# A change to a kernel

A Trainium2 kernel in Tile for eight cores. Each change is traced through the code before it is run; then its result is given, and at the end why.

## The inputs

From the reference program:

~~~python
D_MODEL = 2048
BATCH = 1
SEQ = 512
DEPTH = 1
CHUNK = 64
LEFT_CHUNKS = 8
BAND = LEFT_CHUNKS + 1
N_HEADS = 16
HEAD_DIM = 64
ATTN_WIDTH = N_HEADS * HEAD_DIM
MAX_REL = 128
POOL_WINDOWS = (2, 4, 8, 16)
N_POOL_GROUPS = len(POOL_WINDOWS)
POOL_WIDTH = D_MODEL // 2
POOL_GROUP = POOL_WIDTH // N_POOL_GROUPS
IN_WIDTH = 3 * ATTN_WIDTH + POOL_WIDTH + 2 * D_MODEL
D_FF = ((8 * D_MODEL + 3 * 256 - 1) // (3 * 256)) * 256
EPS = 1e-6
NEG_INF = -1e30
kernel_name = "hybrid_chunk_attn_pool_gated_block"
_drawn_inputs = setup_float32
def setup_float32(seed: int = 0) -> dict:
    key = jax.random.key(0)
    ks = jax.random.split(key, 16)
    f32 = jnp.float32
    def nrm(k, shape, fan_in):
        return jax.random.normal(k, shape, f32) * (fan_in ** -0.5)
    def gain(k, shape):
        return 1.0 + 0.02 * jax.random.normal(k, shape, f32)
    return {
        "x": jax.random.normal(ks[0], (BATCH, SEQ, D_MODEL), f32),
        "norm_mix": gain(ks[1], (DEPTH, D_MODEL)),
        "w_in": nrm(ks[2], (DEPTH, D_MODEL, IN_WIDTH), D_MODEL),
        "rel_bias": 0.1 * jax.random.normal(ks[3], (DEPTH, N_HEADS, 2 * MAX_REL + 1), f32),
        "pool_w": nrm(ks[4], (DEPTH, N_POOL_GROUPS, POOL_GROUP, POOL_GROUP), POOL_GROUP),
        "pool_scale": gain(ks[5], (DEPTH, POOL_WIDTH)),
        "w_branch_a": nrm(ks[6], (DEPTH, ATTN_WIDTH, D_MODEL), ATTN_WIDTH),
        "w_branch_b": nrm(ks[7], (DEPTH, POOL_WIDTH, D_MODEL), POOL_WIDTH),
        "w_out": nrm(ks[8], (DEPTH, D_MODEL, D_MODEL), D_MODEL),
        "norm_ffn": gain(ks[9], (DEPTH, D_MODEL)),
        "w_gate_up": nrm(ks[10], (DEPTH, D_MODEL, 2 * D_FF), D_MODEL),
        "w_down": nrm(ks[11], (DEPTH, D_FF, D_MODEL), D_FF),
        "norm_final": gain(ks[12], (D_MODEL,)),
    }
def setup_float32(seed=0):
    import zlib
    import numpy as np
    out = dict(_drawn_inputs(seed))
    spreads = {}
    factors = {'norm_mix': 5.199,
     'rel_bias': 8.0,
     'pool_scale': 5.705,
     'norm_ffn': 14.193,
     'norm_final': 8.448}
    for name, (base, spread) in spreads.items():
        noise = np.random.default_rng([zlib.crc32(name.encode()), seed]).standard_normal(out[name].shape)
        drawn = base * np.exp(spread * noise) if base else spread * noise
        out[name] = __import__('jax').numpy.asarray(drawn.astype(out[name].dtype))
    for name, factor in factors.items():
        out[name] = (out[name] * factor).astype(out[name].dtype)
    return out
def setup_inputs():
    return {k: jnp.asarray(v).astype(jnp.bfloat16) for k, v in setup_float32(0).items()}
~~~

## The kernel

This version passes the check below.

~~~python
import math
from contextlib import ExitStack
import ml_dtypes
import numpy as np
import concourse.bass as bass
import concourse.tile as tile
from concourse import mybir
BF = mybir.dt.bfloat16
F32 = mybir.dt.float32
ACT = mybir.ActivationFunctionType
ALU = mybir.AluOpType
AX = mybir.AxisListType
ALL = ("core_a", "core_b", "hbm")
GROUPS = [list(range(8))]
D = 2048
S = 512
FF = 5632
FFC = 704
EPS = 1e-6
def input_shard_spec():
    return {
        "w_branch_a": (None, None, ALL),
        "w_branch_b": (None, None, ALL),
        "w_out": (None, None, ALL),
        "w_down": (None, None, ALL),
    }
def _consts():
    ident = np.eye(128)
    cb = np.concatenate([ident, np.fliplr(ident), 2.0 * ident, np.ones((128, 256))], axis=1).astype(ml_dtypes.bfloat16)
    cf = np.eye(128, dtype=np.float32)
    band = np.zeros((4, 128, 3, 128), np.float32)
    for g, w in enumerate((2, 4, 8, 16)):
        for t in range(128):
            n = min(t + 1, w)
            for s in range(max(0, t + 1 - w), t + 1):
                band[g, s, 0, t] += 1.0 / n
                band[g, s, 1, t] += 1.0 / w
            band[g, t, 0, t] -= 1.0
            band[g, t, 1, t] -= 1.0
            for s in range(t + 1 - w, 0):
                band[g, 128 + s, 2, t] += 1.0 / w
    return cb, cf, band.reshape(4 * 128, 384).astype(ml_dtypes.bfloat16)
def kernel(tc, ins, outs):
    nc = tc.nc
    cb_np, cf_np, band_np = _consts()
    cb_d = nc.inline_tensor(cb_np, name="c_bf")
    cf_d = nc.inline_tensor(cf_np, name="c_f32")
    band_d = nc.inline_tensor(band_np, name="c_band")
    x = ins["x"][0]
    w_in = ins["w_in"][0]
    rb = ins["rel_bias"][0]
    out = outs[0][0]
    pid = nc.partition_id(engines=[mybir.EngineType.SP])
    pida = nc.scalar.partition_id()
    es = ExitStack()
    with es:
        cp = es.enter_context(tc.sbuf_pool(name="cp", bufs=1))
        wp = es.enter_context(tc.sbuf_pool(name="wp", bufs=1))
        rp = es.enter_context(tc.sbuf_pool(name="rp", bufs=1))
        sp = es.enter_context(tc.sbuf_pool(name="sp", bufs=2))
        ps = es.enter_context(tc.psum_pool(name="ps", bufs=1))
        def mm_ps(nm="mm"):
            return ps.tile([128, 512], F32, tag="mm", bufs=6, name=nm)
        def tr_ps(nm="tr"):
            return ps.tile([128, 1024], BF, tag="tr", bufs=2, name=nm)
        cb = cp.tile([128, 640], BF, name="cb")
        identf_t = cp.tile([128, 128], F32, name="cf")
        identf = identf_t[:]
        ident = cb[:, 0:128]
        anti = cb[:, 128:256]
        ident2 = cb[:, 256:384]
        ones = cb[:, 384:640]
        wa = wp.tile([128, 8, 256], BF, name="wa")
        wc = wp.tile([128, 8, 256], BF, name="wc")
        wo = wp.tile([128, 16, 256], BF, name="wo")
        wgu = wp.tile([128, 16, 2 * FFC], BF, name="wgu")
        mall = [rp.tile([128, 8, 512], BF, name=f"mall{h}") for h in range(2)]
        xall = [rp.tile([128, 8, 516], BF, name=f"xall{h}") for h in range(2)]
        yall = xall
        ypay = [rp.tile([128, 512], BF, name=f"ypay{h}") for h in range(2)]
        mpay = [rp.tile([128, 512], BF, name=f"mpay{h}") for h in range(2)]
        xpay = [rp.tile([128, 516], BF, name=f"xpay{h}") for h in range(2)]
        Rb = cp.tile([128, 512], F32, name="Rb")
        R2b = cp.tile([128, 512], F32, name="R2b")
        rcol = cp.tile([128, 4], F32, name="rcol")
        tg = cp.tile([128, 2, 4, 256], BF, name="tg")
        x1 = [cp.tile([128, 2, 256], BF, name=f"x1_{h}") for h in range(2)]
        aT = [cp.tile([128, 6, 256], BF, name=f"aT{h}") for h in range(2)]
        gv = cp.tile([26, 128], BF, name="gv")
        gT = cp.tile([128, 26], F32, name="gT")
        gfin = cp.tile([128, 256], BF, name="gfin")
        gmix, psc, gffn = gT[:, 0:16], gT[:, 16:24], gT[:, 24:26]
        mhalf = cp.tile([128, 2], F32, name="mhalf")
        nc.gpsimd.memset(mhalf[:], -0.5)
        warm = cp.tile([128, 512], BF, name="warm")
        nc.vector.memset(warm[:], 1.0)
        s1 = es.enter_context(ExitStack())
        s1p = s1.enter_context(tc.sbuf_pool(name="s1p", bufs=1))
        xT = s1p.tile([128, 16, 512], BF, name="xT")
        win = s1p.tile([128, 16, 1024], BF, name="win")
        qk = s1p.tile([128, 2, 512], BF, name="qk")
        vu = s1p.tile([128, 4, 256], BF, name="vu")
        han = s1p.tile([128, 2, 3, 128], BF, name="han")
        band = s1p.tile([128, 3, 128], BF, name="band")
        pwT = s1p.tile([128, 4, 2, 256], BF, name="pwT")
        xo = s1p.tile([128, 4, 256], BF, name="xo")
        rbx = warm[0:2, :]
        cst = s1p.tile([128, 2], BF, name="cst")
        sqj = wc[:].rearrange("p k n -> p (k n)")
        xr = [s1p.tile([128, 2048], BF, name=f"xr{t}", tag="xr", bufs=3) for t in range(4)]
        pw = s1p.tile([128, 8, 256], BF, name="pw", tag="xr", bufs=3)
        wb = s1p.tile([128, 8, 256], BF, name="wb", tag="xr", bufs=3)
        dp = es.enter_context(tc.tile_pool(name="dp", bufs=1, space=bass.MemoryType.DRAM))
        rbd = dp.tile([2, 512], BF, name="rbd")
        ld = nc.sync.dma_start
        lda = nc.scalar.dma_start
        def wcols(k0, n, ks=slice(0, 16)):
            return w_in[128 * ks.start:128 * ks.stop, bass.ds(pid * n + k0, n)].rearrange("(k p) n -> p k n", p=128)
        lda(out=cb[:], in_=cb_d[:, :])
        ld(out=xr[0][:], in_=x[0:128, :])
        lda(out=gv[0:16, :], in_=ins["norm_mix"][0].rearrange("(k p) -> k p", p=128))
        lda(out=gv[16:24, :], in_=ins["pool_scale"][0].rearrange("(k p) -> k p", p=128))
        lda(out=gv[24:26, :], in_=ins["norm_ffn"][0, bass.ds(pida * 256, 256)].rearrange("(k p) -> k p", p=128))
        ld(out=xr[1][:], in_=x[128:256, :])
        for k in (0, 8):
            ld(out=win[:, k:k + 8, 512:768], in_=wcols(4096, 256, slice(k, k + 8)))
        lda(out=identf, in_=cf_d[:, :])
        ld(out=win[:, :, 768:1024], in_=wcols(6144, 256))
        for n, c0 in enumerate((0, 1024)):
            ld(out=win[:, :, n * 128:(n + 1) * 128], in_=wcols(c0, 128))
        lda(out=rbx[:, 0:257], in_=rb[bass.ds(pida * 2, 2), :])
        ld(out=xr[2][:], in_=x[256:384, :])
        ld(out=xr[3][:], in_=x[384:512, :])
        for n, c0 in enumerate((2048, 3072)):
            ld(out=win[:, :, 256 + n * 128:384 + n * 128], in_=wcols(c0, 128))
        ld(out=band[:], in_=band_d[bass.ds((pid // 2) * 128, 128), :].rearrange("p (a t) -> p a t", a=3))
        nc.vector.tensor_copy(rbx[:, 257:512], rbx[:, 256:257].to_broadcast([2, 255]))
        nc.vector.tensor_scalar(rbx, rbx, 8.0, None, op0=ALU.mult)
        lda(out=rbd[:], in_=rbx)
        for h in range(2):
            for m, off in enumerate((1, 129)):
                src = rbd[h:h + 1, off:off + 128]
                hsrc = bass.AP(tensor=src.tensor, offset=src.offset, ap=[[1, 128], [1, 128]])
                lda(out=han[:, h, m, :], in_=hsrc)
            src = rbd[h:h + 1, 256:257]
            lda(out=cst[:, h:h + 1], in_=bass.AP(tensor=src.tensor, offset=src.offset, ap=[[0, 128], [1, 1]]))
        ld(out=pw[:], in_=ins["pool_w"][0].rearrange("g (a p) e -> p (g a) e", p=128))
        ld(out=wb[:], in_=ins["w_branch_b"][0].rearrange("(k p) n -> p k n", p=128))
        ld(out=wa[:], in_=ins["w_branch_a"][0].rearrange("(k p) n -> p k n", p=128))
        ld(out=xo[:], in_=x[:, bass.ds(pid * 256, 256)].rearrange("(t p) n -> p t n", p=128))
        ld(out=wo[:], in_=ins["w_out"][0].rearrange("(k p) n -> p k n", p=128))
        wguv = ins["w_gate_up"][0]
        for c0, f0, n in ((0, 0, 704), (768, FF, 640), (704, FF + 640, 64)):
            for k in range(0, 16, 4):
                ld(out=wgu[:, k:k + 4, c0:c0 + n],
                   in_=wguv[k * 128:(k + 4) * 128, bass.ds(pid * FFC + f0, n)].rearrange("(k p) n -> p k n", p=128))
        src = ins["norm_final"][bass.ds(pid * 256, 256)]
        ld(out=gfin[:], in_=src.unsqueeze(0).to_broadcast([128, 256]))
        mm = nc.tensor.matmul
        def rstd(dst, ss):
            nc.vector.tensor_scalar(dst, ss, 1.0 / D, EPS, op0=ALU.mult, op1=ALU.add)
            nc.gpsimd.tensor_tensor(dst, dst, mhalf[:, 0:dst.shape[-1]], ALU.pow)
        def rows_bcast(dst, cols):
            p = mm_ps("rbc")
            for i, c in enumerate(cols):
                rx = sp.tile([128, 128], F32, name="rx")
                nc.vector.tensor_copy(rx[:], c.to_broadcast([128, 128]))
                mm(p[:, 128 * i:128 * (i + 1)], lhsT=rx[:], rhs=identf, start=True, stop=True)
            nc.vector.tensor_copy(dst, p[:, 0:256])
        def bc3(ap2, n):
            return ap2.unsqueeze(1).to_broadcast([128, n, ap2.shape[-1]])
        def warmup():
            p = mm_ps("warm")
            for _ in range(9):
                mm(p[:], lhsT=warm[:, 0:128], rhs=warm[:], start=True, stop=True)
        def gains():
            p = tr_ps("gtr")
            nc.tensor.transpose(p[:, 0:26], gv[:], ident[0:26, 0:26])
            nc.vector.tensor_copy(gT[:], p[:, 0:26])
        def xpose(t):
            for b in range(2):
                p = tr_ps("xtr")
                for j in range(8):
                    k = 8 * b + j
                    nc.tensor.transpose(p[:, 128 * j:128 * (j + 1)], xr[t][:, 128 * k:128 * (k + 1)], ident)
                g = gmix[:, 8 * b:8 * b + 5].unsqueeze(2).to_broadcast([128, 5, 128])
                nc.vector.tensor_tensor(xT[:, 8 * b:8 * b + 5, 128 * t:128 * (t + 1)],
                                        p[:, 0:640].rearrange("p (k t) -> p k t", k=5), g, ALU.mult)
                for j in range(5, 8):
                    k = 8 * b + j
                    nc.scalar.activation(xT[:, k, 128 * t:128 * (t + 1)], p[:, 128 * j:128 * j + 128], ACT.Copy,
                                         scale=gmix[:, k:k + 1])
            ss = sp.tile([128, 1], F32, name="ss")
            nc.scalar.activation(sqj, xr[t][:], ACT.Square, accum_out=ss[:])
            rstd(rcol[:, t:t + 1], ss[:])
        def rb_half(hf):
            rows_bcast(Rb[:, 256 * hf:256 * hf + 256], [rcol[:, 2 * hf + i:2 * hf + i + 1] for i in range(2)])
        def proj(p, hf, c0, m, ks=range(16)):
            tk = slice(256 * hf, 256 * hf + 256)
            for k in ks:
                mm(p[:, 256 * m:256 * m + 256], lhsT=win[:, k, c0 + 128 * m:c0 + 128 * m + 128], rhs=xT[:, k, tk],
                   start=(k == 0), stop=(k == 15))
        def qk_evac(p, hf):
            tk = slice(256 * hf, 256 * hf + 256)
            nc.vector.tensor_tensor(qk[:, :, tk], p[:].rearrange("p (m t) -> p m t", m=2), bc3(Rb[:, tk], 2), ALU.mult)
        def vu_mm(t):
            p = mm_ps("vup")
            for k in range(16):
                mm(p[:, 0:256], lhsT=xT[:, k, 128 * t:128 * t + 128], rhs=win[:, k, 256:512], start=(k == 0), stop=(k == 15))
            nc.scalar.activation(vu[:, t, :], p[:, 0:256], ACT.Copy, scale=rcol[:, t:t + 1])
        def gates_evac(p, hf, ab):
            tk = slice(256 * hf, 256 * hf + 256)
            z = sp.tile([128, 2, 256], F32, name="zg", tag="zf")
            nc.vector.tensor_tensor(z[:], p[:].rearrange("p (m t) -> p m t", m=2), bc3(Rb[:, tk], 2), ALU.mult)
            nc.scalar.activation(tg[:, hf, 2 * ab:2 * ab + 2, :], z[:], ACT.Tanh, scale=0.5)
        def gates(hf, ab):
            p = mm_ps("gp")
            for m in range(2):
                proj(p, hf, 512 + 256 * ab, m)
            gates_evac(p, hf, ab)
        Ps, PTs = {}, {}
        def scores(t):
            P = Ps[t] = s1p.tile([128, 2, 512], BF, name="P", bufs=2)
            nk = 128 * (t + 1)
            sps = []
            for h in range(2):
                s = mm_ps("sp")
                sps.append(s)
                hp = slice(64 * h, 64 * h + 64)
                mm(s[:, 0:nk], lhsT=qk[hp, 0, 128 * t:128 * t + 128], rhs=qk[hp, 1, 0:nk], start=True, stop=False)
            for h in range(2):
                s = sps[h]
                if t >= 2:
                    mm(s[:, 0:nk - 256], lhsT=han[:, h, 2, :], rhs=ones[:, 0:nk - 256], start=False, stop=False)
                if t >= 1:
                    mm(s[:, nk - 256:nk - 128], lhsT=han[:, h, 1, :], rhs=anti, start=False, stop=False)
                mm(s[:, nk - 128:nk], lhsT=han[:, h, 0, :], rhs=anti, start=False, stop=True)
                mx = sp.tile([128, 1], F32, name="mx")
                nc.vector.tensor_reduce(mx[:], s[:, 0:nk], AX.X, ALU.max)
                nb = sp.tile([128, 1], F32, name="nb")
                nc.vector.tensor_scalar(nb[:], mx[:], -0.125, None, op0=ALU.mult)
                sm = sp.tile([128, 1], F32, name="sm")
                nc.scalar.activation(P[:, h, 0:nk], s[:, 0:nk], ACT.Exp, bias=nb[:], scale=0.125, accum_out=sm[:])
                rs = sp.tile([128, 1], F32, name="rs")
                nc.vector.reciprocal(rs[:], sm[:])
                nc.vector.tensor_scalar(P[:, h, 0:nk], P[:, h, 0:nk], rs[:], None, op0=ALU.mult)
        def ptrans(t):
            P = Ps[t]
            nk = 128 * (t + 1)
            pt = tr_ps("ptr")
            for h in range(2):
                for j in range(t + 1):
                    nc.tensor.transpose(pt[:, 512 * h + 128 * j:512 * h + 128 * j + 128], P[:, h, 128 * j:128 * j + 128], ident)
            PT = PTs[t] = s1p.tile([128, 2, 512], BF, name="PT", bufs=2)
            nc.vector.tensor_copy(PT[:, :, 0:nk], pt[:].rearrange("p (h k) -> p h k", h=2)[:, :, 0:nk])
        def pv(yp, t):
            PT = PTs[t]
            c0 = 128 * (t % 2)
            for h in range(2):
                for j in range(t + 1):
                    mm(yp[64 * h:64 * h + 64, c0:c0 + 128], lhsT=vu[:, j, 64 * h:64 * h + 64],
                       rhs=PT[:, h, 128 * j:128 * j + 128], start=(j == 0), stop=(j == t))
            mm(yp[:, 256 + c0:256 + c0 + 128], lhsT=vu[:, t, 128:256], rhs=band[:, 0 if t == 0 else 1, :],
               start=True, stop=(t == 0))
            if t >= 1:
                mm(yp[:, 256 + c0:256 + c0 + 128], lhsT=vu[:, t - 1, 128:256], rhs=band[:, 2, :], start=False, stop=True)
        def y_evac(yp, hf):
            nc.scalar.activation(ypay[hf][:], yp[:], ACT.Copy)
        def fold_tr(g):
            p = tr_ps("pwtr")
            for a in range(2):
                for e in range(2):
                    nc.tensor.transpose(p[:, 256 * e + 128 * a:256 * e + 128 * a + 128], pw[:, 2 * g + a, 128 * e:128 * e + 128], ident)
            sc = psc[:, 2 * g:2 * g + 2].unsqueeze(2).to_broadcast([128, 2, 256])
            nc.vector.tensor_tensor(pwT[:, g], p[:, 0:512].rearrange("p (e c) -> p e c", e=2), sc, ALU.mult)
        def fold_mm(g):
            p = mm_ps("wcp")
            for a in range(2):
                for e in range(2):
                    mm(p[:, 256 * a:256 * a + 256], lhsT=pwT[:, g, e, 128 * a:128 * a + 128],
                       rhs=wb[:, 2 * g + e, :], start=(e == 0), stop=(e == 1))
            nc.scalar.activation(wc[:, 2 * g:2 * g + 2, :], p[:].rearrange("p (a n) -> p a n", a=2), ACT.Copy)
        def merge(hf):
            pa, pb = mm_ps("pa"), mm_ps("pb")
            for m in range(2):
                for k in range(8):
                    mm(pa[:, 256 * m:256 * m + 256], lhsT=wa[:, k, 128 * m:128 * m + 128],
                       rhs=yall[hf][:, k, 0:256], start=(k == 0), stop=(k == 7))
                for k in range(8):
                    mm(pb[:, 256 * m:256 * m + 256], lhsT=wc[:, k, 128 * m:128 * m + 128],
                       rhs=yall[hf][:, k, 256:512], start=(k == 0), stop=(k == 7))
                c = slice(256 * m, 256 * m + 256)
                t1 = sp.tile([128, 256], F32, name="t1", tag="zf")
                t2 = sp.tile([128, 256], F32, name="t2", tag="zf")
                nc.vector.scalar_tensor_tensor(t1[:], tg[:, hf, m, :], 1.0, pa[:, c], op0=ALU.add, op1=ALU.mult)
                nc.vector.scalar_tensor_tensor(t2[:], tg[:, hf, 2 + m, :], 1.0, pb[:, c], op0=ALU.add, op1=ALU.mult)
                nc.vector.tensor_tensor(mpay[hf][:, c], t1[:], t2[:], ALU.add)
        def wout(hf):
            p = mm_ps("op")
            sq = sp.tile([128, 2, 256], BF, name="sq1", bufs=1)
            for m in range(2):
                c = slice(256 * m, 256 * m + 256)
                for k in range(16):
                    mm(p[:, c], lhsT=wo[:, k, 128 * m:128 * m + 128],
                       rhs=mall[hf][:, k // 2, 256 * (k % 2):256 * (k % 2) + 256], start=(k == 0), stop=False)
                for i in range(2):
                    mm(p[:, 256 * m + 128 * i:256 * m + 128 * i + 128], lhsT=xo[:, 2 * hf + i, 128 * m:128 * m + 128], rhs=ident2,
                       start=False, stop=(i == 1))
                nc.scalar.activation(sq[:, m, :], p[:, c], ACT.Square, scale=0.5)
                nc.vector.tensor_scalar(xpay[hf][:, c], p[:, c], 0.5, gffn[:, m:m + 1], op0=ALU.mult, op1=ALU.mult)
                nc.vector.tensor_scalar(x1[hf][:, m, :], p[:, c], 0.5, None, op0=ALU.mult)
            return sq
        def x_stats(hf, sq):
            p = mm_ps("ssp")
            for i in range(2):
                for m in range(2):
                    mm(p[:, i:i + 1], lhsT=sq[:, m, 128 * i:128 * i + 128], rhs=ones[:, 0:1], start=(m == 0), stop=(m == 1))
            nc.vector.tensor_copy(xpay[hf][:, 512:514], p[:, 0:2])
            nc.vector.tensor_tensor(xpay[hf][:, 514:516], p[:, 0:2], xpay[hf][:, 512:514], ALU.subtract)
        def ffn_rows(hf):
            ss = sp.tile([128, 2], F32, name="ss2")
            nc.vector.tensor_reduce(ss[:], xall[hf][:, :, 512:516].rearrange("p r (l t) -> p t r l", l=2), AX.XY, ALU.add)
            r2 = sp.tile([128, 2], F32, name="r2")
            rstd(r2[:], ss[:])
            rows_bcast(R2b[:, 256 * hf:256 * hf + 256], [r2[:, i:i + 1] for i in range(2)])
        def gu_mm(hf, p, c, c0):
            for k in range(16):
                mm(p[:, c:c + 256], lhsT=wgu[:, k, c0:c0 + 128], rhs=xall[hf][:, k // 2, 256 * (k % 2):256 * (k % 2) + 256],
                   start=(k == 0), stop=(k == 15))
        def gu_last(hf, mid=None):
            tk = slice(256 * hf, 256 * hf + 256)
            p = mm_ps("gup")
            gu_mm(hf, p, 0, 640)
            if mid:
                mid()
            z = sp.tile([128, 256], F32, name="zf5", tag="zf")
            nc.vector.tensor_tensor(z[:], p[:, 0:256], R2b[:, tk], ALU.mult)
            s = sp.tile([128, 256], F32, name="sf5", tag="sf")
            nc.scalar.activation(s[64:128, :], z[0:64, :], ACT.Silu)
            nc.vector.tensor_tensor(aT[hf][64:128, 5, :], s[64:128, :], z[64:128, :], ALU.mult)
        def gu_tile(hf, j):
            tk = slice(256 * hf, 256 * hf + 256)
            p = mm_ps("gup")
            for gu in range(2):
                gu_mm(hf, p, 256 * gu, gu * 768 + 128 * j)
            z = sp.tile([128, 2, 256], F32, name="zf")
            nc.vector.tensor_tensor(z[:], p[:].rearrange("p (m t) -> p m t", m=2), bc3(R2b[:, tk], 2), ALU.mult)
            s = sp.tile([128, 256], F32, name="sf")
            nc.scalar.activation(s[:], z[:, 0, :], ACT.Silu)
            nc.vector.tensor_tensor(aT[hf][:, j, :], s[:], z[:, 1, :], ALU.mult)
        with tc.collective(replica_groups=GROUPS, sems=6,
                           shared_outs=[b[:] for b in (*mall, *xall)]) as cc:
            def bcast(i, dst, src, whole):
                inc = cc.remote_dma_broadcast_einops(dst, src, remote_sem=cc.sems[i], repeat="R p f -> S p R f")
                cc.wait_inc(cc.sems[i], inc, acquire=[whole])
            with tc.manual_schedule(engines={mybir.EngineType.PE}):
                warmup()
                gains()
                xpose(0)
                xpose(1)
                gp = [mm_ps("gp") for m in range(2)]
                for k in (0, 8):
                    for m in range(2):
                        proj(gp[m], 0, 512, m, range(k, k + 8))
                rb_half(0)
                for m in range(2):
                    z = sp.tile([128, 256], F32, name="zg0", tag="zf")
                    nc.vector.tensor_tensor(z[:], gp[m][:, 256 * m:256 * m + 256], Rb[:, 0:256], ALU.mult)
                    nc.scalar.activation(tg[:, 0, m, :], z[:], ACT.Tanh, scale=0.5)
                gates(0, 1)
                p = mm_ps("qkp")
                for m in range(2):
                    proj(p, 0, 0, m)
                qk_evac(p, 0)
                for h in range(2):
                    nc.vector.tensor_scalar(han[:, h, 2, :], cst[:, h:h + 1].to_broadcast([128, 128]), 1.0 / 128, None, op0=ALU.mult)
                    nc.vector.memset(han[0:64, h, 0, 0:64], -1e30)
                xpose(2)
                xpose(3)
                scores(0)
                p = mm_ps("qkp")
                proj(p, 1, 0, 0)
                rb_half(1)
                scores(1)
                proj(p, 1, 0, 1)
                qk_evac(p, 1)
                vu_mm(0)
                ptrans(0)
                ptrans(1)
                vu_mm(1)
                yp = mm_ps("yp")
                pv(yp, 0)
                pv(yp, 1)
                y_evac(yp, 0)
                bcast(0, yall[0][:, :, 0:512], ypay[0][:], yall[0][:])
                vu_mm(2)
                vu_mm(3)
                for g in range(4):
                    fold_tr(g)
                    if g >= 2:
                        fold_mm(g - 2)
                scores(2)
                fold_mm(2)
                fold_mm(3)
                scores(3)
                merge(0)
                bcast(2, mall[0][:], mpay[0][:], mall[0][:])
                ptrans(2)
                ptrans(3)
                yp = mm_ps("yp")
                pv(yp, 2)
                pv(yp, 3)
                y_evac(yp, 1)
                bcast(1, yall[1][:, :, 0:512], ypay[1][:], yall[1][:])
                gates(1, 0)
                sq = wout(0)
                p = mm_ps("gp")
                proj(p, 1, 768, 0)
                x_stats(0, sq)
                bcast(4, xall[0][:], xpay[0][:], xall[0][:])
                proj(p, 1, 768, 1)
                gates_evac(p, 1, 1)
                merge(1)
                bcast(3, mall[1][:], mpay[1][:], mall[1][:])
                gu_last(0, lambda: ffn_rows(0))
                gu_tile(0, 0)
                sq = wout(1)
                s1.close()
                s2p = es.enter_context(tc.sbuf_pool(name="s2p", bufs=1, reuse_waits="tile"))
                wdn = s2p.tile([128, 44, 256], BF, name="wdn")
                wdv = ins["w_down"][0]
                wd5 = wdv.rearrange("(c r) n -> r c n", c=8)
                for j in range(5):
                    ld(out=wdn[:, 8 * j:8 * j + 8, :], in_=wd5[128 * j:128 * j + 128, :, :])
                for e in range(2):
                    ld(out=wdn[64 * e:64 * e + 64, 40:44, :], in_=wd5[640:704, e::2, :])
                actall = [s2p.tile([128, 8, 1280], BF, name=f"actall{h}") for h in range(2)]
                hx = [s2p.tile([128, 8, 256], BF, name=f"hx{h}") for h in range(2)]
                xfp = [s2p.tile([128, 258], BF, name=f"xfp{t}") for t in range(4)]
                xf = [xall[t // 2][:, :, 258 * (t % 2):258 * (t % 2) + 258] for t in range(4)]
                gu_tile(0, 1)
                x_stats(1, sq)
                bcast(5, xall[1][:], xpay[1][:], xall[1][:])
        def down(t):
            hf, i = t // 2, t % 2
            p = mm_ps("dn")
            tk = slice(128 * i, 128 * i + 128)
            for j in range(6):
                for c in range(8 if j < 5 else 4):
                    if j < 5:
                        lt = actall[hf][:, c, 256 * j + 128 * i:256 * j + 128 * i + 128]
                    else:
                        lt = hx[hf][:, 2 * c, tk]
                    mm(p[:, 0:256], lhsT=lt, rhs=wdn[:, 8 * j + c, :], start=(j == 0 and c == 0), stop=(j == 5 and c == 3))
                if j == 0:
                    for m in range(2):
                        mm(p[:, 128 * m:128 * m + 128], lhsT=x1[hf][:, m, tk], rhs=ident, start=False, stop=False)
            ss = sp.tile([128, 1], F32, name="ssf")
            sj = sp.tile([128, 256], BF, name="sqf")
            nc.scalar.activation(sj[:], p[:, 0:256], ACT.Square, accum_out=ss[:])
            nc.vector.tensor_tensor(xfp[t][:, 0:256], p[:, 0:256], gfin[:], ALU.mult)
            nc.vector.tensor_copy(xfp[t][:, 256:257], ss[:])
            nc.vector.tensor_tensor(xfp[t][:, 257:258], ss[:], xfp[t][:, 256:257], ALU.subtract)
        with tc.collective(replica_groups=GROUPS, sems=8,
                           shared_outs=[b[:] for b in (*actall, *hx, *xall)]) as cc:
            def send_act(hf, i):
                return cc.remote_dma_broadcast_einops(actall[hf][:, :, 512 * i:min(512 * i + 512, 1280)],
                                                      aT[hf][:, 2 * i:min(2 * i + 2, 5), :].rearrange("p j t -> p (j t)"),
                                                      remote_sem=cc.sems[hf], repeat="R p f -> S p R f")
            def send_last(hf):
                inc = cc.remote_dma_broadcast_einops(hx[hf][0:64, :, :], aT[hf][64:128, 5, :], remote_sem=cc.sems[2 + hf],
                                                     repeat="R p f -> S p R f")
                cc.wait_inc(cc.sems[2 + hf], inc, acquire=[hx[hf][:]])
                ld(out=hx[hf][64:128, 0::2, :], in_=hx[hf][0:64, 1::2, :])
            def finish(t):
                inc = cc.remote_dma_broadcast_einops(xf[t], xfp[t][:], remote_sem=cc.sems[4 + t], repeat="R p f -> S p R f")
                cc.wait_inc(cc.sems[4 + t], inc, acquire=[xf[t]])
                ss = sp.tile([128, 1], F32, name="ssg")
                nc.vector.tensor_reduce(ss[:], xf[t][:, :, 256:258], AX.XY, ALU.add)
                r = sp.tile([128, 1], F32, name="rf")
                rstd(r[:], ss[:])
                o = mall[t % 2][:].rearrange("p r n -> p (r n)")[:, 2048 * (t // 2):2048 * (t // 2) + 2048].rearrange("p (r n) -> p r n", r=8)
                nc.vector.tensor_scalar(o, xf[t][:, :, 0:256], r[:], None, op0=ALU.mult)
                ld(out=out[128 * t:128 * t + 128, :], in_=o.rearrange("p r n -> p (r n)"))
            with tc.manual_schedule(engines={mybir.EngineType.PE}):
                send_last(0)
                inc = send_act(0, 0)
                for j in (2, 3):
                    gu_tile(0, j)
                inc += send_act(0, 1)
                gu_tile(0, 4)
                inc += send_act(0, 2)
                cc.wait_inc(cc.sems[0], inc, acquire=[actall[0][:]])
                gu_last(1, lambda: ffn_rows(1))
                send_last(1)
                inc = 0
                for i in range(3):
                    for j in range(2 * i, min(2 * i + 2, 5)):
                        gu_tile(1, j)
                    inc += send_act(1, i)
                cc.wait_inc(cc.sems[1], inc, acquire=[actall[1][:]])
                for t in range(4):
                    down(t)
                    finish(t)
~~~

## The check

Each version is built for the chip and then run in the instruction-level simulator with its race detector on. The run must end, and the outputs must be finite and agree with the reference within bounds. A version can fail by a data race, a semaphore race, a deadlock, NaN or inf, wrong values, a read of memory that it has not written, or a refusal by the build. The simulator fills memory that was never written with NaN and refuses most reads of bytes that still belong to an earlier tile. Tile gives a tile its slot at its first write; tiles of one tag take their slots in the order in which the code first writes them, while other ready work may be reordered; a deadlock over slots is found when the kernel is built.

## Change 1, to the kernel above

~~~diff
--- before.py
+++ after.py
@@ -51,7 +51,6 @@
     rb = ins["rel_bias"][0]
     out = outs[0][0]
     pid = nc.partition_id(engines=[mybir.EngineType.SP])
-    pida = nc.scalar.partition_id()
     es = ExitStack()
     with es:
         cp = es.enter_context(tc.sbuf_pool(name="cp", bufs=1))
@@ -74,7 +73,7 @@
         wc = wp.tile([128, 8, 256], BF, name="wc")
         wo = wp.tile([128, 16, 256], BF, name="wo")
         wgu = wp.tile([128, 16, 2 * FFC], BF, name="wgu")
-        mall = [rp.tile([128, 8, 512], BF, name=f"mall{h}") for h in range(2)]
+        mall = [rp.tile([128, 8, 516], BF, name=f"mall{h}") for h in range(2)]
         xall = [rp.tile([128, 8, 516], BF, name=f"xall{h}") for h in range(2)]
         yall = xall
         ypay = [rp.tile([128, 512], BF, name=f"ypay{h}") for h in range(2)]
@@ -86,7 +85,8 @@
         tg = cp.tile([128, 2, 4, 256], BF, name="tg")
         x1 = [cp.tile([128, 2, 256], BF, name=f"x1_{h}") for h in range(2)]
         aT = [cp.tile([128, 6, 256], BF, name=f"aT{h}") for h in range(2)]
-        gv = cp.tile([26, 128], BF, name="gv")
+        gv = cp.tile([16, 128], BF, name="gv")
+        gv2 = cp.tile([10, 128], BF, name="gv2")
         gT = cp.tile([128, 26], F32, name="gT")
         gfin = cp.tile([128, 256], BF, name="gfin")
         gmix, psc, gffn = gT[:, 0:16], gT[:, 16:24], gT[:, 24:26]
@@ -100,12 +100,12 @@
         win = s1p.tile([128, 16, 1024], BF, name="win")
         qk = s1p.tile([128, 2, 512], BF, name="qk")
         vu = s1p.tile([128, 4, 256], BF, name="vu")
-        han = s1p.tile([128, 2, 3, 128], BF, name="han")
+        han = s1p.tile([128, 2, 2, 128], BF, name="han")
         band = s1p.tile([128, 3, 128], BF, name="band")
         pwT = s1p.tile([128, 4, 2, 256], BF, name="pwT")
-        xo = s1p.tile([128, 4, 256], BF, name="xo")
+        xo = cp.tile([128, 4, 256], BF, name="xo")
         rbx = warm[0:2, :]
-        cst = s1p.tile([128, 2], BF, name="cst")
+        rfar = s1p.tile([2, 1], F32, name="rfar")
         sqj = wc[:].rearrange("p k n -> p (k n)")
         xr = [s1p.tile([128, 2048], BF, name=f"xr{t}", tag="xr", bufs=3) for t in range(4)]
         pw = s1p.tile([128, 8, 256], BF, name="pw", tag="xr", bufs=3)
@@ -118,9 +118,7 @@
             return w_in[128 * ks.start:128 * ks.stop, bass.ds(pid * n + k0, n)].rearrange("(k p) n -> p k n", p=128)
         lda(out=cb[:], in_=cb_d[:, :])
         ld(out=xr[0][:], in_=x[0:128, :])
-        lda(out=gv[0:16, :], in_=ins["norm_mix"][0].rearrange("(k p) -> k p", p=128))
-        lda(out=gv[16:24, :], in_=ins["pool_scale"][0].rearrange("(k p) -> k p", p=128))
-        lda(out=gv[24:26, :], in_=ins["norm_ffn"][0, bass.ds(pida * 256, 256)].rearrange("(k p) -> k p", p=128))
+        lda(out=gv[:], in_=ins["norm_mix"][0].rearrange("(k p) -> k p", p=128))
         ld(out=xr[1][:], in_=x[128:256, :])
         for k in (0, 8):
             ld(out=win[:, k:k + 8, 512:768], in_=wcols(4096, 256, slice(k, k + 8)))
@@ -128,34 +126,37 @@
         ld(out=win[:, :, 768:1024], in_=wcols(6144, 256))
         for n, c0 in enumerate((0, 1024)):
             ld(out=win[:, :, n * 128:(n + 1) * 128], in_=wcols(c0, 128))
-        lda(out=rbx[:, 0:257], in_=rb[bass.ds(pida * 2, 2), :])
         ld(out=xr[2][:], in_=x[256:384, :])
         ld(out=xr[3][:], in_=x[384:512, :])
-        for n, c0 in enumerate((2048, 3072)):
-            ld(out=win[:, :, 256 + n * 128:384 + n * 128], in_=wcols(c0, 128))
-        ld(out=band[:], in_=band_d[bass.ds((pid // 2) * 128, 128), :].rearrange("p (a t) -> p a t", a=3))
-        nc.vector.tensor_copy(rbx[:, 257:512], rbx[:, 256:257].to_broadcast([2, 255]))
-        nc.vector.tensor_scalar(rbx, rbx, 8.0, None, op0=ALU.mult)
-        lda(out=rbd[:], in_=rbx)
-        for h in range(2):
-            for m, off in enumerate((1, 129)):
-                src = rbd[h:h + 1, off:off + 128]
-                hsrc = bass.AP(tensor=src.tensor, offset=src.offset, ap=[[1, 128], [1, 128]])
-                lda(out=han[:, h, m, :], in_=hsrc)
-            src = rbd[h:h + 1, 256:257]
-            lda(out=cst[:, h:h + 1], in_=bass.AP(tensor=src.tensor, offset=src.offset, ap=[[0, 128], [1, 1]]))
-        ld(out=pw[:], in_=ins["pool_w"][0].rearrange("g (a p) e -> p (g a) e", p=128))
-        ld(out=wb[:], in_=ins["w_branch_b"][0].rearrange("(k p) n -> p k n", p=128))
-        ld(out=wa[:], in_=ins["w_branch_a"][0].rearrange("(k p) n -> p k n", p=128))
-        ld(out=xo[:], in_=x[:, bass.ds(pid * 256, 256)].rearrange("(t p) n -> p t n", p=128))
-        ld(out=wo[:], in_=ins["w_out"][0].rearrange("(k p) n -> p k n", p=128))
+        def loads_mid():
+            ld(out=rbx[:, 0:257], in_=rb[bass.ds(pid * 2, 2), :])
+            for n, c0 in enumerate((2048, 3072)):
+                ld(out=win[:, :, 256 + n * 128:384 + n * 128], in_=wcols(c0, 128))
+            ld(out=band[:], in_=band_d[bass.ds((pid // 2) * 128, 128), :].rearrange("p (a t) -> p a t", a=3))
+            nc.vector.tensor_copy(rfar[:], rbx[:, 256:257])
+            nc.vector.tensor_scalar(rbx[:, 0:257], rbx[:, 0:257], rfar[:], 8.0, op0=ALU.subtract, op1=ALU.mult)
+            nc.vector.memset(rbx[:, 257:512], 0.0)
+            ld(out=rbd[:], in_=rbx)
+            ld(out=pw[:], in_=ins["pool_w"][0].rearrange("g (a p) e -> p (g a) e", p=128))
+            src = rbd[0:1, 1:129]
+            for h in range(2):
+                ld(out=han[:, h], in_=bass.AP(tensor=src.tensor, offset=src.offset + 512 * h, ap=[[1, 128], [128, 2], [1, 128]]))
+            ld(out=gv2[0:8, :], in_=ins["pool_scale"][0].rearrange("(k p) -> k p", p=128))
+            ld(out=gv2[8:10, :], in_=ins["norm_ffn"][0, bass.ds(pid * 256, 256)].rearrange("(k p) -> k p", p=128))
+            ld(out=wa[:], in_=ins["w_branch_a"][0].rearrange("(k p) n -> p k n", p=128))
+            ld(out=wb[:], in_=ins["w_branch_b"][0].rearrange("(k p) n -> p k n", p=128))
+            ld(out=xo[:], in_=x[:, bass.ds(pid * 256, 256)].rearrange("(t p) n -> p t n", p=128))
+            ld(out=wo[:], in_=ins["w_out"][0].rearrange("(k p) n -> p k n", p=128))
         wguv = ins["w_gate_up"][0]
-        for c0, f0, n in ((0, 0, 704), (768, FF, 640), (704, FF + 640, 64)):
-            for k in range(0, 16, 4):
-                ld(out=wgu[:, k:k + 4, c0:c0 + n],
-                   in_=wguv[k * 128:(k + 4) * 128, bass.ds(pid * FFC + f0, n)].rearrange("(k p) n -> p k n", p=128))
-        src = ins["norm_final"][bass.ds(pid * 256, 256)]
-        ld(out=gfin[:], in_=src.unsqueeze(0).to_broadcast([128, 256]))
+        def load_gu(pieces, gate=False):
+            for n, (c0, f0, w, k0, k1) in enumerate(pieces):
+                if gate and n == 0:
+                    nc.gpsimd.memset(wgu[0:1, k0:k0 + 1, c0:c0 + 1], 0.0)
+                ld(out=wgu[:, k0:k1, c0:c0 + w],
+                   in_=wguv[k0 * 128:k1 * 128, bass.ds(pid * FFC + f0, w)].rearrange("(k p) n -> p k n", p=128))
+        GA = [(0, 0, 704, k, k + 4) for k in range(0, 16, 4)]
+        UP = [(768, FF, 640, k, k + 4) for k in range(0, 16, 4)]
+        UL = [(704, FF + 640, 64, 0, 16)]
         mm = nc.tensor.matmul
         def rstd(dst, ss):
             nc.vector.tensor_scalar(dst, ss, 1.0 / D, EPS, op0=ALU.mult, op1=ALU.add)
@@ -173,10 +174,11 @@
             p = mm_ps("warm")
             for _ in range(9):
                 mm(p[:], lhsT=warm[:, 0:128], rhs=warm[:], start=True, stop=True)
-        def gains():
+        def gains(c0, gv):
+            n = gv.shape[0]
             p = tr_ps("gtr")
-            nc.tensor.transpose(p[:, 0:26], gv[:], ident[0:26, 0:26])
-            nc.vector.tensor_copy(gT[:], p[:, 0:26])
+            nc.tensor.transpose(p[:, 0:n], gv[:], ident[0:n, 0:n])
+            nc.vector.tensor_copy(gT[:, c0:c0 + n], p[:, 0:n])
         def xpose(t):
             for b in range(2):
                 p = tr_ps("xtr")
@@ -230,8 +232,6 @@
                 mm(s[:, 0:nk], lhsT=qk[hp, 0, 128 * t:128 * t + 128], rhs=qk[hp, 1, 0:nk], start=True, stop=False)
             for h in range(2):
                 s = sps[h]
-                if t >= 2:
-                    mm(s[:, 0:nk - 256], lhsT=han[:, h, 2, :], rhs=ones[:, 0:nk - 256], start=False, stop=False)
                 if t >= 1:
                     mm(s[:, nk - 256:nk - 128], lhsT=han[:, h, 1, :], rhs=anti, start=False, stop=False)
                 mm(s[:, nk - 128:nk], lhsT=han[:, h, 0, :], rhs=anti, start=False, stop=True)
@@ -296,19 +296,19 @@
                 nc.vector.scalar_tensor_tensor(t2[:], tg[:, hf, 2 + m, :], 1.0, pb[:, c], op0=ALU.add, op1=ALU.mult)
                 nc.vector.tensor_tensor(mpay[hf][:, c], t1[:], t2[:], ALU.add)
         def wout(hf):
-            p = mm_ps("op")
             sq = sp.tile([128, 2, 256], BF, name="sq1", bufs=1)
             for m in range(2):
+                p = mm_ps("op")
                 c = slice(256 * m, 256 * m + 256)
                 for k in range(16):
-                    mm(p[:, c], lhsT=wo[:, k, 128 * m:128 * m + 128],
+                    mm(p[:, 0:256], lhsT=wo[:, k, 128 * m:128 * m + 128],
                        rhs=mall[hf][:, k // 2, 256 * (k % 2):256 * (k % 2) + 256], start=(k == 0), stop=False)
                 for i in range(2):
-                    mm(p[:, 256 * m + 128 * i:256 * m + 128 * i + 128], lhsT=xo[:, 2 * hf + i, 128 * m:128 * m + 128], rhs=ident2,
+                    mm(p[:, 128 * i:128 * i + 128], lhsT=xo[:, 2 * hf + i, 128 * m:128 * m + 128], rhs=ident2,
                        start=False, stop=(i == 1))
-                nc.scalar.activation(sq[:, m, :], p[:, c], ACT.Square, scale=0.5)
-                nc.vector.tensor_scalar(xpay[hf][:, c], p[:, c], 0.5, gffn[:, m:m + 1], op0=ALU.mult, op1=ALU.mult)
-                nc.vector.tensor_scalar(x1[hf][:, m, :], p[:, c], 0.5, None, op0=ALU.mult)
+                nc.scalar.activation(sq[:, m, :], p[:, 0:256], ACT.Square, scale=0.5)
+                nc.vector.tensor_scalar(xpay[hf][:, c], p[:, 0:256], 0.5, gffn[:, m:m + 1], op0=ALU.mult, op1=ALU.mult)
+                nc.vector.tensor_scalar(x1[hf][:, m, :], p[:, 0:256], 0.5, None, op0=ALU.mult)
             return sq
         def x_stats(hf, sq):
             p = mm_ps("ssp")
@@ -353,9 +353,10 @@
             def bcast(i, dst, src, whole):
                 inc = cc.remote_dma_broadcast_einops(dst, src, remote_sem=cc.sems[i], repeat="R p f -> S p R f")
                 cc.wait_inc(cc.sems[i], inc, acquire=[whole])
-            with tc.manual_schedule(engines={mybir.EngineType.PE}):
+            with tc.manual_schedule(engines={mybir.EngineType.PE, mybir.EngineType.Pool}):
                 warmup()
-                gains()
+                loads_mid()
+                gains(0, gv)
                 xpose(0)
                 xpose(1)
                 gp = [mm_ps("gp") for m in range(2)]
@@ -373,7 +374,6 @@
                     proj(p, 0, 0, m)
                 qk_evac(p, 0)
                 for h in range(2):
-                    nc.vector.tensor_scalar(han[:, h, 2, :], cst[:, h:h + 1].to_broadcast([128, 128]), 1.0 / 128, None, op0=ALU.mult)
                     nc.vector.memset(han[0:64, h, 0, 0:64], -1e30)
                 xpose(2)
                 xpose(3)
@@ -393,8 +393,10 @@
                 pv(yp, 1)
                 y_evac(yp, 0)
                 bcast(0, yall[0][:, :, 0:512], ypay[0][:], yall[0][:])
+                load_gu(UL + GA + UP[:1], gate=True)
                 vu_mm(2)
                 vu_mm(3)
+                gains(16, gv2)
                 for g in range(4):
                     fold_tr(g)
                     if g >= 2:
@@ -404,7 +406,7 @@
                 fold_mm(3)
                 scores(3)
                 merge(0)
-                bcast(2, mall[0][:], mpay[0][:], mall[0][:])
+                bcast(2, mall[0][:, :, 0:512], mpay[0][:], mall[0][:])
                 ptrans(2)
                 ptrans(3)
                 yp = mm_ps("yp")
@@ -412,6 +414,8 @@
                 pv(yp, 3)
                 y_evac(yp, 1)
                 bcast(1, yall[1][:, :, 0:512], ypay[1][:], yall[1][:])
+                load_gu(UP[1:], gate=True)
+                ld(out=gfin[:], in_=ins["norm_final"][bass.ds(pid * 256, 256)].unsqueeze(0).to_broadcast([128, 256]))
                 gates(1, 0)
                 sq = wout(0)
                 p = mm_ps("gp")
@@ -421,23 +425,24 @@
                 proj(p, 1, 768, 1)
                 gates_evac(p, 1, 1)
                 merge(1)
-                bcast(3, mall[1][:], mpay[1][:], mall[1][:])
-                gu_last(0, lambda: ffn_rows(0))
-                gu_tile(0, 0)
-                sq = wout(1)
+                bcast(3, mall[1][:, :, 0:512], mpay[1][:], mall[1][:])
                 s1.close()
                 s2p = es.enter_context(tc.sbuf_pool(name="s2p", bufs=1, reuse_waits="tile"))
                 wdn = s2p.tile([128, 44, 256], BF, name="wdn")
+                actall = [s2p.tile([128, 8, 1280], BF, name=f"actall{h}") for h in range(2)]
+                hx = [s2p.tile([128, 8, 256], BF, name=f"hx{h}") for h in range(2)]
+                xfp = [s2p.tile([128, 258], BF, name=f"xfp{t}") for t in range(4)]
+                xf = [mall[t // 2][:, :, 258 * (t % 2):258 * (t % 2) + 258] for t in range(4)]
+                nc.gpsimd.memset(wdn[0:1, 0:1, 0:1], 0.0)
                 wdv = ins["w_down"][0]
                 wd5 = wdv.rearrange("(c r) n -> r c n", c=8)
                 for j in range(5):
                     ld(out=wdn[:, 8 * j:8 * j + 8, :], in_=wd5[128 * j:128 * j + 128, :, :])
                 for e in range(2):
                     ld(out=wdn[64 * e:64 * e + 64, 40:44, :], in_=wd5[640:704, e::2, :])
-                actall = [s2p.tile([128, 8, 1280], BF, name=f"actall{h}") for h in range(2)]
-                hx = [s2p.tile([128, 8, 256], BF, name=f"hx{h}") for h in range(2)]
-                xfp = [s2p.tile([128, 258], BF, name=f"xfp{t}") for t in range(4)]
-                xf = [xall[t // 2][:, :, 258 * (t % 2):258 * (t % 2) + 258] for t in range(4)]
+                gu_last(0, lambda: ffn_rows(0))
+                gu_tile(0, 0)
+                sq = wout(1)
                 gu_tile(0, 1)
                 x_stats(1, sq)
                 bcast(5, xall[1][:], xpay[1][:], xall[1][:])
@@ -462,7 +467,7 @@
             nc.vector.tensor_copy(xfp[t][:, 256:257], ss[:])
             nc.vector.tensor_tensor(xfp[t][:, 257:258], ss[:], xfp[t][:, 256:257], ALU.subtract)
         with tc.collective(replica_groups=GROUPS, sems=8,
-                           shared_outs=[b[:] for b in (*actall, *hx, *xall)]) as cc:
+                           shared_outs=[b[:] for b in (*actall, *hx, *mall)]) as cc:
             def send_act(hf, i):
                 return cc.remote_dma_broadcast_einops(actall[hf][:, :, 512 * i:min(512 * i + 512, 1280)],
                                                       aT[hf][:, 2 * i:min(2 * i + 2, 5), :].rearrange("p j t -> p (j t)"),
@@ -472,17 +477,18 @@
                                                      repeat="R p f -> S p R f")
                 cc.wait_inc(cc.sems[2 + hf], inc, acquire=[hx[hf][:]])
                 ld(out=hx[hf][64:128, 0::2, :], in_=hx[hf][0:64, 1::2, :])
-            def finish(t):
+            def send(t):
                 inc = cc.remote_dma_broadcast_einops(xf[t], xfp[t][:], remote_sem=cc.sems[4 + t], repeat="R p f -> S p R f")
                 cc.wait_inc(cc.sems[4 + t], inc, acquire=[xf[t]])
+            def finish(t):
                 ss = sp.tile([128, 1], F32, name="ssg")
                 nc.vector.tensor_reduce(ss[:], xf[t][:, :, 256:258], AX.XY, ALU.add)
                 r = sp.tile([128, 1], F32, name="rf")
                 rstd(r[:], ss[:])
-                o = mall[t % 2][:].rearrange("p r n -> p (r n)")[:, 2048 * (t // 2):2048 * (t // 2) + 2048].rearrange("p (r n) -> p r n", r=8)
+                o = xall[t % 2][:].rearrange("p r n -> p (r n)")[:, 2048 * (t // 2):2048 * (t // 2) + 2048].rearrange("p (r n) -> p r n", r=8)
                 nc.vector.tensor_scalar(o, xf[t][:, :, 0:256], r[:], None, op0=ALU.mult)
                 ld(out=out[128 * t:128 * t + 128, :], in_=o.rearrange("p r n -> p (r n)"))
-            with tc.manual_schedule(engines={mybir.EngineType.PE}):
+            with tc.manual_schedule(engines={mybir.EngineType.PE, mybir.EngineType.Pool}):
                 send_last(0)
                 inc = send_act(0, 0)
                 for j in (2, 3):
@@ -499,6 +505,12 @@
                         gu_tile(1, j)
                     inc += send_act(1, i)
                 cc.wait_inc(cc.sems[1], inc, acquire=[actall[1][:]])
+            with tc.manual_schedule(engines={mybir.EngineType.PE, mybir.EngineType.Pool, mybir.EngineType.DVE,
+                                             mybir.EngineType.Activation}):
                 for t in range(4):
                     down(t)
-                    finish(t)
+                    send(t)
+                    if t in (1, 2):
+                        finish(t - 1)
+                finish(2)
+                finish(3)
~~~

### Trace

**1. The hunks in order.**
- `pida` goes; every core-indexed load now uses `pid` on SP.
- `mall` goes from 512 to 516 columns. `gv` is split into `gv` [16,128] and `gv2` [10,128].
- `han` drops plane 2. `xo` moves from `s1p` to `cp`. `cst` gives way to `rfar`, [2,1] F32.
- The middle loads move into `loads_mid`, all on SP. The bias has its far value subtracted, and `wa` now precedes `wb`.
- The `wgu` loads are split into `GA`, `UP` and `UL`, each batch behind a one-element Pool memset.
- `gains` takes a column and a tile. `scores` loses the far matmul. `wout` takes one PSUM tile per `m`.
- Pool joins the manual schedule. `bcast` 2 and 3 write `mall[..][:, :, 0:512]`.
- `s1.close()` and the `wdn` loads move ahead of `gu_last(0)`.
- `xf` moves to `mall`, the output staging to `xall`, and the shared list follows. `finish` is split into `send` and `finish`, in a last block that also orders DVE and Activation.

**2. Bias values.** Does dropping the far term keep the softmax? `han[p,m,q]` is `rbd[off+p+q]` with `off` 1 or 129. Through `anti`, p = 127-k, so the diagonal block receives `rbd[128+q-k]` and the block before it `rbd[256+q-k]`. Older blocks have distance at least 129, hence clipped index 256. The new line subtracts `rfar`, which is column 256, from columns 0 to 256, and 257 to 511 are memset to 0. Every logit of a head falls by the same constant, and older blocks need exactly 0. Softmax does not change under that shift. The difference is rounded to bf16; for values near 3 the error is under 0.01 in a logit, which is small. The factor 8 cancels `scale=0.125`.

**3. The `han` source pattern.** The offset is 1 + 512h with `[[1,128],[128,2],[1,128]]`. The last element for h=0 is 1+127+128+127 = 383, and for h=1 it is 895, inside 2×512. The middle step of 128 turns off=1 into off=129, as the two planes need. The destination `han[:, h]` is [128,2,128], so the shapes agree. The mask memset on `han[0:64, h, 0, 0:64]` is written after `loads_mid()`, so it lands on loaded data: rows k ≥ 64, queries below 64.

**4. Operands of the new vector lines.** `rfar` is a F32 pointer scalar on partitions 0 and 1, the partitions of `rbx`, beside an immediate 8.0. The Trainium skill's Vector engine page allows a per-partition scalar operand, and an immediate is fp32. Input and output coincide exactly, not partially. `rfar` is a separate tile, so writing column 256 does not disturb the scalar. The copy to `rfar` then its use is a same-engine dependency, which Tile tracks.

**5. `rbx` aliases `warm`.** Could the bias load overwrite what the warmup reads? `warmup()` now stands before `loads_mid()`, so the load is a write after those reads, and it orders after PE.

**6. SP queue and tag `xr`.** The first writes come in the order xr0, xr1, xr2, xr3, pw, wb over 3 slots. xr3 waits for `xpose(0)`, pw for `xpose(1)`, wb for `xpose(2)`. Does anything before those on PE need a later SP load? `xpose(0)` and `xpose(1)` need `gv` and `cb` from the ACT queue plus xr0 and xr1. The gate and qk projections use `win` columns 512 to 1023 and 0 to 255, loaded before xr2. `xpose(2)` comes before `scores(0)`, which needs `han`, queued ahead of wb. `vu_mm` needs `win` 256 to 511, the second load in `loads_mid`. No loop forms.

**7. Gains.** `gv2[0:8]` and `gv2[8:10]` fill all ten rows; `gains(16, gv2)` transposes [10,128] with `ident[0:10, 0:10]` into `gT[:, 16:26]`. The first reader of `psc` is `fold_tr(0)`, right after, and `gffn` is read in `wout(0)`. `gmix` comes from `gains(0, gv)` before `xpose(0)`. The bf16 transpose count is 10, even, so the half-word warning on the PSUM page does not bite.

**8. `wgu` coverage and gates.** GA covers 0 to 703, UL 704 to 767, UP 768 to 1407, each for k 0 to 15: `UL + GA + UP[:1]`, then `UP[1:]`. Each memset byte lies inside the first piece of its batch (k=0, column 704; k=4, column 768), so the later DMA overwrites the zero. Both batches precede `gu_last(0)`. The memset is in SBUF, legal on GpSimd.

**9. Pool in program order.** Can Pool block itself? Its work is `pow`, memsets and whatever the broadcasts place there; the printed lines do not show which engine holds `wait_inc`. Should it be Pool, each wait needs only the same-numbered broadcast of the peers, all issued earlier in the same program. Every dependency of Pool's work points backwards, with PE also in order. The memset of `wdn` waits for `s1p` readers, the last being `proj(p, 1, 768, 1)` and `merge(1)`'s predecessors, all written before it.

**10. Use after `s1.close()`.** `wout(1)` now runs after the close. It reads `wo`, `mall`, `xo`, `ident2`, `gffn`. `xo` was the only one in `s1p`, and it now sits in `cp`. `gu_last`, `gu_tile`, `ffn_rows` and `x_stats` touch only `sp`, `wp`, `rp`, `cp` and the PSUM pool `ps`. That closes it.

**11. Space in bytes.** The total is close to 208 KiB, so the change is counted. `s1p` loses 512 (`han`) and 2048 (`xo`); `cst` and `rfar` cancel after padding. `cp` gains 2048 and 256, `rp` gains 128. On the first-phase peak the net is -128. `s1p` holds about 79.6 thousand bytes against `s2p`'s roughly 73.9 thousand, so the second phase stays below despite its 2432 more. The limit is not newly crossed.

**12. PSUM in `wout`.** The two `op` tiles each use columns 0 to 255 and one open group at a time: k=0 starts, k=1 to 15 and the two `ident2` matmuls accumulate. Tag `mm` has 6 slots and no older tile stays held. In `scores` for t ≥ 2, columns 0 to nk-257 receive only the first `start=True` matmul; the PSUM page says the last-matmul flag has no observable effect on hardware, so on a chip the read is sound.

**13. `mall` and `xall` swap.** Columns 512 to 515 of `mall` stay unwritten until `xf`, and `wout` reads at most column 511. `xf[1]` spans 258 to 515, so every byte is written before the reduce of 256:258. May a peer write `mall[1]` while `wout(1)` reads it? `mall` is in the second collective's `shared_outs`, entered after `wout(1)`. `o` in `xall` spans 4096 of 4128 columns; its last readers are `gu_tile(1, 4)` and earlier, before `down(0)` on PE, and `bcast(5)` was acquired earlier. No second-phase broadcast targets `xall`.

**14. The tail.** The order is down 0, send 0, down 1, send 1, finish 0, down 2, send 2, finish 1, down 3, send 3, finish 2, finish 3. Semaphores 4 to 7 are one per `t`, each waited once. `finish(t)` always follows `send(t)`. Tags `ssf`, `ssg` and `rf` with 2 slots are reused in the same order. In-order DVE meets finish 0 before down 2's evacuation; it waits on peers' send 0 and on Pool's `pow`, which stands behind send 1, and neither needs anything later. PE has 6 banks of slack meanwhile.

**15. Weighing.** No step reached a failure. The riskiest new access is the remote write of `xf` into `mall`, closed by `shared_outs=[b[:] for b in (*actall, *hx, *mall)]` and by `wout(1)` standing before that line. The residue is how the builder treats Pool waits in a manual schedule. The forecast is a pass.

Verdict before the run: it passes the check (chance of passing: 80 in 100).

### Result

The version passed the check.

## Why change 1 passed

A near version deadlocked:

~~~text
concourse.bass_interp.DeadlockException: Deadlock detected!
Core 0, ins I-1020, BassTilePoolBoundary (release boundary of pool s1p) from kernel.py::429 deadlocked waiting for instruction I-1154, InstMatmult from kernel.py::307 to complete in instruction I-1020
Core 0, ins I-1020, BassTilePoolBoundary (release boundary of pool s1p) from kernel.py::429 deadlocked waiting for instruction I-1133, InstMatmult from kernel.py::307 to complete in instruction I-1020
Core 0, ins I-1020, BassTilePoolBoundary (release boundary of pool s1p) from kernel.py::429 deadlocked waiting for instruction I-1860, BassTileRelease from test.py::544 to start in instruction I-1020
[cut]
~~~

From that version to this one:

~~~diff
--- before.py
+++ after.py
@@ -104,5 +104,5 @@
         band = s1p.tile([128, 3, 128], BF, name="band")
         pwT = s1p.tile([128, 4, 2, 256], BF, name="pwT")
-        xo = s1p.tile([128, 4, 256], BF, name="xo")
+        xo = cp.tile([128, 4, 256], BF, name="xo")
         rbx = warm[0:2, :]
         rfar = s1p.tile([2, 1], F32, name="rfar")
~~~

The riskiest spot is `s1.close()`, which this change moves ahead of `sq = wout(1)`. `wout` still reads `xo` in `lhsT=xo[:, 2 * hf + i, 128 * m:128 * m + 128]`. The line that keeps this right is `xo = cp.tile([128, 4, 256], BF, name="xo")`: `cp` stays open to the end, so closing `s1p` need not wait for `wout(1)`.

The near version differs only in `s1p.tile` for `xo`. Its message has I-1020, the release boundary of `s1p`, waiting for matmuls I-1154 and I-1133 and for release I-1860. Counted from the hunk headers, `kernel.py::429` is `s1.close()` and `kernel.py::307` is the `ident2` matmul in `wout`, which reads `xo`. Both matmuls are numbered after the boundary, so they belong to `wout(1)`, one per `m`; I-1860 is likely the release of `xo`.

The rest of the cycle is likely this. `nc.gpsimd.memset(wdn[0:1, 0:1, 0:1], 0.0)` needs the space behind the boundary. Pool is in program order, so the `pow` of `ffn_rows(0)` stands behind that memset. PE is in program order too, so the row matmuls of `ffn_rows(0)`, which need the `pow`, hold back `wout(1)`.

The message shows a pool's release boundary waiting for matmuls that read one of its tiles and for a tile release; Tile makes a tile's release depend on all of the tile's accessors, so the boundary waits for every reader. In the kernel before the change, `s1.close()` stood after `sq = wout(1)`, the last reader of `xo` in `s1p`, so the boundary's wait for it pointed backwards.

On a chip. No chip run of this version is shown, and a pass in the simulator leaves that open.

The trace in hindsight. The forecast was right. Step 10 decided it: `xo` was the only `s1p` tile that `wout(1)` reads, and it had moved to `cp`. It did not trace the cycle that would otherwise form. 

Recounted: -128 bytes on the first-phase peak, 79648 bytes in `s1p`, source offsets 383 and 895.

Step 9 rested on an unprinted placement of `wait_inc`; by default it executes nothing and holds no engine. Step 13 rested on what entering a collective orders; the pass settles that for the checker only. Step 15 ranked the `xf` write as riskiest, while the near run shows `xo` was the closer danger.

To carry over. When a pool's close is moved earlier in a kernel with in-order engines, list every tile that later code still reads and check that none lives in the closed pool: its release boundary waits for those reads, while work ahead of them may wait for the boundary.
